# A change to a kernel

A Trainium2 kernel in raw Bass. Each change is traced through the code before it is run; then its result is given, and at the end why.

## The inputs

From the reference program:

~~~python
D_MODEL = 1024
BATCH = 1
SEQ = 512
DEPTH = 1
DEC_BATCH = 1
DEC_SEQ = 1024
PAST_LEN = 128
D_RWKV = 512
RWKV_HEAD = 64
RWKV_HEADS = D_RWKV // RWKV_HEAD
W_LORA = 32
A_LORA = 32
G_LORA = 96
GN_EPS = 64e-5
C_CONV = 512
CONV_W = 31
LN_EPS = 1e-5
N_BRANCHES = 2
N_EXPERTS = 16
D_FF_EXPERT = 1024
CAPACITY_FACTOR = 2
RMS_EPS = 1e-6
RWKV_COLS = 3 * D_RWKV + 2 * W_LORA + 2 * A_LORA + G_LORA
IN_COLS = RWKV_COLS + 2 * C_CONV + N_BRANCHES * D_MODEL
kernel_name = "hybrid_rwkv7_conformer_ec_moe_encoder"
_drawn_inputs = setup_inputs
def setup_inputs(seed: int = 0) -> dict:
    key = jax.random.key(seed)
    ks = jax.random.split(key, 32)
    L, D, E, F = DEPTH, D_MODEL, N_EXPERTS, D_FF_EXPERT
    f32 = jnp.float32
    nrm = lambda k, shape, s: jax.random.normal(k, shape, f32) * s
    return {
        "x_prompt": nrm(ks[0], (BATCH, SEQ, D), 1.0),
        "x_sample": nrm(ks[1], (DEC_BATCH, DEC_SEQ, D), 1.0),
        "norm_mix": 1.0 + nrm(ks[2], (L, D), 0.05),
        "w_in": nrm(ks[3], (L, D, IN_COLS), D ** -0.5),
        "shift_mu_prev": jax.random.uniform(ks[4], (L, RWKV_COLS), f32, 0.0, 0.5),
        "shift_mu_next": jax.random.uniform(ks[5], (L, RWKV_COLS), f32, 0.0, 0.5),
        "decay_w0": jax.random.uniform(ks[6], (L, 2, D_RWKV), f32, -5.0, -1.0),
        "decay_up": nrm(ks[7], (L, 2, W_LORA, D_RWKV), 0.1),
        "iclr_a0": nrm(ks[8], (L, 2, D_RWKV), 0.1),
        "iclr_up": nrm(ks[9], (L, 2, A_LORA, D_RWKV), 0.1),
        "gate_up": nrm(ks[10], (L, G_LORA, D_RWKV), G_LORA ** -0.5),
        "k_k": 0.85 + nrm(ks[11], (L, D_RWKV), 0.05),
        "k_a": 1.0 + nrm(ks[12], (L, D_RWKV), 0.05),
        "r_k": nrm(ks[13], (L, RWKV_HEADS, RWKV_HEAD), 0.1),
        "lnx_w": 1.0 + nrm(ks[14], (L, D_RWKV), 0.05),
        "lnx_b": nrm(ks[15], (L, D_RWKV), 0.02),
        "w_o_rwkv": nrm(ks[16], (L, D_RWKV, D), D_RWKV ** -0.5),
        "dw_kernel": nrm(ks[17], (L, CONV_W, C_CONV), CONV_W ** -0.5),
        "dw_bias": nrm(ks[18], (L, C_CONV), 0.02),
        "conv_ln_w": 1.0 + nrm(ks[19], (L, C_CONV), 0.05),
        "conv_ln_b": nrm(ks[20], (L, C_CONV), 0.02),
        "w_o_conv": nrm(ks[21], (L, C_CONV, D), C_CONV ** -0.5),
        "w_out": nrm(ks[22], (L, D, D), D ** -0.5),
        "norm_ffn": 1.0 + nrm(ks[23], (L, D), 0.05),
        "router_w": nrm(ks[24], (L, D, E), D ** -0.5),
        "router_b": nrm(ks[25], (L, E), 0.01),
        "exp_w_gate": nrm(ks[26], (L, E, D, F), D ** -0.5),
        "exp_w_up": nrm(ks[27], (L, E, D, F), D ** -0.5),
        "exp_w_down": nrm(ks[28], (L, E, F, D), F ** -0.5),
        "norm_final": 1.0 + nrm(ks[29], (D,), 0.05),
    }
def setup_inputs(seed=0):
    import zlib
    import numpy as np
    out = dict(_drawn_inputs(seed))
    spreads = {}
    factors = {'decay_up': 4.592,
     'iclr_a0': 3.725,
     'k_k': 3.644,
     'k_a': 2.898,
     'lnx_w': 3.434,
     'lnx_b': 7.835,
     'dw_bias': 4.051,
     'conv_ln_b': 5.72,
     'router_b': 25.484,
     'conv_ln_w': 3.485,
     'norm_ffn': 2.703}
    for name, (base, spread) in spreads.items():
        noise = np.random.default_rng([zlib.crc32(name.encode()), seed]).standard_normal(out[name].shape)
        drawn = base * np.exp(spread * noise) if base else spread * noise
        out[name] = __import__('jax').numpy.asarray(drawn.astype(out[name].dtype))
    for name, factor in factors.items():
        out[name] = (out[name] * factor).astype(out[name].dtype)
    return out
~~~

## The kernel

This version passes the check below. Parts that the changes do not touch are left out, as marked.

~~~python
import numpy as np
import concourse.bass as bass
from concourse import mybir
from contextlib import ExitStack
F32 = mybir.dt.float32
U32 = mybir.dt.uint32
F32R = mybir.dt.float32r
ALU = mybir.AluOpType
ACT = mybir.ActivationFunctionType
AXIS = mybir.AxisListType
P = 128
D = 1024
KD = D // P
T_PROMPT, T_SAMPLE = 512, 1024
T = T_PROMPT + T_SAMPLE
BLK = 512
NB = T // BLK
DR = 512
HEADS, HD = 8, 64
HP = DR // P
# ... lines 21 to 24 left out
CT = CC // P
# ... lines 26 to 29 left out
CAP = [2 * T_PROMPT // E, 2 * T_SAMPLE // E]
CH = 64
NCH = T // CH
# ... lines 33 to 61 left out
    def put(name, value, at=0):
# ... lines 63 to 71 left out
        after = t[:, None] > t[None, :] if d == 0 else t[:, None] < t[None, :]
# ... lines 73 to 82 left out
    put("eye", np.tile(np.eye(16).reshape(1, 256), (P, 1)))
# ... lines 84 to 91 left out
        self.eng, self.sem, self.base, self.n = eng, sem, 0, 0
# ... lines 93 to 97 left out
    def link(self, ins):
        self.count(ins)
        self.wait()
# ... lines 101 to 113 left out
def allocate(nc, ctx, g):
    g.sb = lambda name, shape, dt=F32: ctx.enter_context(nc.sbuf_tensor(name, shape, dt))
    g.banks = ctx.enter_context(nc.psum_tensor("bank", [P, 8 * BLK], F32))
# ... lines 117 to 119 left out
    def con(name, at=0, n=None, rows=slice(0, P)):
# ... lines 121 to 127 left out
    g.conv_dram = nc.dram_tensor("conv_dram", (P, CT, T), F32).ap()
    g.sg_dram = nc.dram_tensor("sg_dram", (GLORA, T), F32).ap()
    g.features = nc.dram_tensor("features_dram", (2, NCH // 2, P, HP, 8 * CH), F32).ap()
# ... lines 131 to 133 left out
    g.x_dram = nc.dram_tensor("x_dram", (NCH // 2, P, 2 * BASE * BASE), F32).ap()
# ... lines 135 to 148 left out
    for hp, at in enumerate(GROUP_AT):
# ... lines 150 to 173 left out
    for i, at in enumerate(GROUP_AT):
# ... lines 175 to 180 left out
def project(nc, a, g):
    with ExitStack() as ctx:
        sb = lambda name, shape, dt=F32: ctx.enter_context(nc.sbuf_tensor(name, shape, dt))
        sem = nc.alloc_semaphore
# ... lines 185 to 197 left out
        part = [work[:, sum(sizes[:n]):sum(sizes[:n + 1])] for n in range(len(sizes))]
# ... lines 199 to 202 left out
        AR, KB = pairs(part[11]), pairs(part[12])
# ... lines 204 to 215 left out
        squared, halved, summed, logged, rooted, normed = (
            sem(f"p_{n}") for n in ("squared", "halved", "summed", "logged", "rooted", "normed"))
# ... lines 218 to 267 left out
        with nc.Block() as block:
# ... lines 269 to 348 left out
            def _(pe):
                def sums(b):
# ... lines 351 to 353 left out
                    for h in range(2):
# ... lines 355 to 362 left out
                        mm.then_inc(summed, 1)
# ... lines 364 to 401 left out
                def turn(p, j, out):
                    done, src = ((l_a, AR[:, :, 0, :]), (v_b, KB[:, :, 1, :]), (v_k, KB[:, :, 0, :]))[j]
                    pe.wait_ge(done, p + 1)
# ... lines 405 to 450 left out
                pe.wait_ge(rooted, NB)
# ... lines 452 to 462 left out
            def _(pool):
                tt = nc.gpsimd.tensor_tensor
                def low(t):
# ... lines 466 to 503 left out
            def _(act):
# ... lines 505 to 509 left out
                def squares(b, h):
                    act.wait_ge(x_in[b][h], 16)
                    if b == 2:
                        act.wait_ge(summed, h + 1)
                    nc.scalar.activation(square[b][h], x[b][:, 4 * h:4 * h + 4, :], ACT.Square).then_inc(squared, 1)
                def root(b):
                    act.wait_ge(summed, 2 * b + 2)
                    act.wait_ge(normed, KD * b)
# ... lines 518 to 520 left out
                    nc.scalar.activation(inv, inv, ACT.Exp, scale=-0.5).then_inc(rooted, 1)
                def h_top(b):
                    for n in range(4):
                        act.wait_ge(normed, KD * b + 2 * n + 2)
# ... lines 525 to 669 left out
            def _(dve):
                ch = Chain(dve, dve_step)
                tt, ts, stt = nc.vector.tensor_tensor, nc.vector.tensor_scalar, nc.vector.scalar_tensor_tensor
                def fold(b):
                    for h in range(2):
                        dve.wait_ge(squared, 2 * b + h + 1)
                        v = square[b][h]
                        tt(v[:, 0:2, :], v[:, 0:2, :], v[:, 2:4, :], ALU.add).then_inc(halved, 1)
                def low(b, n):
# ... lines 679 to 682 left out
                def scale(b, ks):
                    for k in ks:
                        stt(x[b][:, k, :], x[b][:, k, :], g.v("norm_mix", k), inv, ALU.mult, ALU.mult).then_inc(normed, 1)
# ... lines 686 to 690 left out
                for b in range(NB):
                    dve.wait_ge(rooted, b + 1)
# ... lines 693 to 804 left out
MIX_ORDER = (1, 2, 0)
MIX_TILES = 2 * KD
QT = BLK // P
BASE = 16
BLOCKS = HD // BASE
PITCH = BASE * HD + BASE
def scan(nc, a, g):
    DIRS = range(2)
    L4 = range(HP)
    ROWS = [slice(0, HD), slice(HD, P)]
    LEVELS, AHEAD, RING = 2, 4, 5
    N_PAIRS = NCH // 2
    with ExitStack() as ctx:
        sb = lambda name, shape, dt=F32: ctx.enter_context(nc.sbuf_tensor(name, shape, dt))
        sem = nc.alloc_semaphore
        two = lambda name, shape: [sb(f"{name}{d}", shape) for d in DIRS]
# ... lines 821 to 826 left out
        AR = [[FE[d][s][:, :, 0:2, :] for s in range(2)] for d in DIRS]
        KB = [[FE[d][s][:, :, 2:4, :] for s in range(2)] for d in DIRS]
# ... lines 829 to 835 left out
        XC = many("xc", [P, HP, 2, BASE])
# ... lines 837 to 841 left out
        GB = [sb(f"gb{s}", [P, BASE, BASE]) for s in range(2)]
        XB = [sb(f"xb{s}", [P, BASE, 2, BASE]) for s in range(2)]
        outer, outer_v = sb("outer", [P, BASE, BASE]), sb("outer_v", [P, BASE, BASE])
        cv, lnw, lnb, ya = g.cv, g.lnw, g.lnb, g.ya
        c_sums, c_more, c_inv = ya[0], ya[1], ya[2]
        in_fe = lambda d, s: [FE[d][s][:, q, :, :].rearrange("p x t -> p (x t)") for q in range(QT)]
        yb, vt, sq = in_fe(0, 0), in_fe(1, 0), in_fe(0, 1)
        small = sb("small", [P, 4, QT, HEADS])
        heads = lambda v: v.rearrange("p (h c) -> p h c", c=HD)
        each = lambda v: v.unsqueeze(2).to_broadcast([P, HEADS, HD])
        first_rows = lambda q: slice(MIX_ORDER[0] * BLK + q * P, MIX_ORDER[0] * BLK + (q + 1) * P)
# ... lines 853 to 865 stand in the diff
        a_x, a_g, a_y, a_r = (sems(f"a_{n}") for n in ("x", "g", "y", "r"))
        p_x, p_step, p_c = sems("p_x"), sem("s_p_step"), sem("s_p_c")
        v_step, v_first, v_conv = sem("s_v_step"), sem("s_v_first"), sem("s_v_conv")
        bank = g.bank
# ... lines 870 to 872 left out
        EARLY, LATE = (4, 5), (6, 7)
        FILL = [EARLY, (0, 1), (2, 3)]
        def pair_of(j, part):
            return FILL[(3 * j + part) % 3] if j < AHEAD else EARLY
        def mk(name, at=0, n=None):
            base, full = CON[name]
            return masks[:, base - N_CON + at:base - N_CON + at + (full if n is None else n)]
        def chunk_of(d, i):
            return i if d == 0 else NCH - 1 - i
        def inner(d, i):
            at = i % 2 if d == 0 else 1 - i % 2
            return slice(at * CH, (at + 1) * CH)
# ... lines 885 to 888 left out
        def inverted(eng, m):
            if m == 0:
                eng.wait_ge(v_first, 1)
            else:
                eng.wait_ge(p_c, m)
        def featured(eng, d, i):
            eng.wait_ge(l_f[d][i // 2 % 2], 16 * (i // 4 + 1))
        with nc.Block() as block:
            @block.sync
            def _(sp):
                sp.dma_start(masks[:], a["con"][:, N_CON:N_CON_ALL]).then_inc(mask_in, 16)
                def features(m):
                    for d in DIRS:
                        if m >= 2:
                            sp.wait_ge(m_c[d], 2 * m - 2)
                            sp.wait_ge(a_r[d], 2 * m - 2)
                        c = m if d == 0 else N_PAIRS - 1 - m
                        sp.dma_start(FE[d][m % 2][:].rearrange("p h x t -> p (h x t)"),
                                     g.features[d, c, :, :, :].rearrange("p h c -> p (h c)")).then_inc(l_f[d][m % 2], 16)
# ... lines 908 to 918 left out
                def keys(i):
                    for d in DIRS:
                        if i >= 2:
                            sp.wait_ge(v_f[d], i - 1)
                        rows = slice(chunk_of(d, i) * CH, (chunk_of(d, i) + 1) * CH)
                        sp.dma_start(PRE[d][i % 2][HD:P, :, :].rearrange("p h c -> p (h c)"), g.k_tok[d, rows, :])\
                          .then_inc(l_k[d][i % 2], 16)
                def values(i):
                    for d in DIRS:
                        if i >= 2:
                            sp.wait_ge(m_s[d], i - 1)
                        rows = slice(chunk_of(d, i) * CH, (chunk_of(d, i) + 1) * CH)
                        sp.dma_start(ST[d][i % 2][HD:P, :, :].rearrange("p h c -> p (h c)"), g.v_tok[rows, :])\
                          .then_inc(l_v[d][i % 2], 16)
                def lower(d, i):
                    sp.wait_ge(v_m[d], i + 1)
                    out = g.g_dram[d, i, :].rearrange("(h r e) -> h r e", h=HP, r=2)[:, :, 0:HD * CH]
                    for r in range(2):
                        sp.dma_start(out[:, r, :].rearrange("h (t c) -> t h c", c=CH), ALL[d][i % RING][ROWS[r], :, G_, :])\
                          .then_inc(g_out[d][i % 2], 16)
                def diagonal(i):
# ... lines 940 to 957 stand in the diff
                        at = ((i % 2) * 2 + d) * HEADS * BLOCKS
                        src = g.x_dram[m, at:at + HEADS * BLOCKS, :]
                        sp.dma_start(XC[d][i % 2][:].rearrange("p h x c -> p h (x c)"),
                                     src.rearrange("(h k) (p e) -> (k p) h e", h=HP, p=BASE)).then_inc(l_x[d][i % 2], 16)
                features(0)
                features(1)
                for i in range(2):
                    for d in DIRS:
                        lower(d, i)
                diagonal(0)
                diagonal(1)
                features(2)
                for d in DIRS:
                    lower(d, 2)
                tokens(0)
                inverses(0)
                keys(0)
                values(0)
                compact(0)
                compact(1)
                for d in DIRS:
# ... lines 979 to 984 stand in the diff
                def finished(i):
                    for d in DIRS:
                        for s in range(2):
                            sp.wait_ge(y_out[d][s], 16 * (DONE_AT + 1) // 2)
                    for q in range(QT):
                        if i == 0:
                            sp.wait_ge(c_normed, CT)
                            sp.dma_start(ya[q][:], g.y_dram[0, first_rows(q), :]).then_inc(ya_in[q], 16)
                        else:
                            d = i - 1
                            sp.wait_ge(m_c[d], NCH - 2)
                            sp.wait_ge(a_r[d], NCH - 2)
                            if i == 1:
                                sp.dma_start(yb[q], g.y_dram[1, first_rows(q), :]).then_inc(yb_in[q], 16)
                            else:
# ... lines 1000 to 1017 stand in the diff
                    if i == 1:
# ... lines 1019 to 1029 stand in the diff
                    for s in range(2):
                        sp.wait_ge(y_out[d][s], 16 * NCH // 2)
            @block.tensor
            def _(pe):
                def level_n(d, i, n):
                    s = i % 2
                    if n == 0:
                        if i == 0:
                            pe.wait_ge(v_m[1], AHEAD)
                        pe.wait_ge(p_x[d], i + 1)
# ... lines 1040 to 1044 left out
                    for hp in L4:
                        for r in ROWS:
# ... lines 1047 to 1049 left out
                def level_x(d, i, n):
                    if i == 0 and n == 0:
                        for e in DIRS:
                            pe.wait_ge(v_c[e], AHEAD)
# ... lines 1054 to 1102 left out
                def products(d, j):
# ... lines 1104 to 1109 left out
                    else:
                        for e in DIRS:
                            if j > AHEAD:
                                pe.wait_ge(v_c[e], j)
                                pe.wait_ge(a_g[e], j - AHEAD)
# ... lines 1115 to 1149 left out
                def body(i):
# ... lines 1151 to 1166 left out
                    if pre:
                        products(1, i + AHEAD)
# ... lines 1169 to 1172 left out
                    if pre:
                        products_c(i + AHEAD)
                    if post:
                        state(1, i - 1)
                def conv_sum(ready, value, done):
                    pe.wait_ge(ready, value)
                    for half in range(2):
                        mm = nc.tensor.matmul(c_banks[:, half, :], g.c("ones"), in_half(c_sums[:])[:, half, :],
                                              start=True, stop=True)
                    mm.then_inc(done, 1)
                pe.wait_ge(g.s_const, 32)
                for j in range(AHEAD):
                    for d in DIRS:
                        products(d, j)
# ... lines 1187 to 1195 stand in the diff
                for d in DIRS:
                    full(d, NCH - 1)
                for d in DIRS:
                    state(d, NCH - 1)
            @block.scalar
            def _(act):
# ... lines 1202 to 1239 left out
                def conv_silu(i):
                    act.wait_ge(c_normed, i + 1)
                    nc.scalar.activation(cv[:, i, :], cv[:, i, :], ACT.Silu, bias=g.v("conv_ln_b", i),
                                         scale=g.v("conv_ln_w", i))
                def square(q):
                    act.wait_ge(f_centred, q + 1)
                    act.wait_ge(m_c[0], NCH)
                    act.wait_ge(a_r[0], NCH)
                    nc.scalar.activation(sq[q], ya[q][:], ACT.Square).then_inc(f_squared, 1)
                def root():
                    act.wait_ge(f_summed, QT)
                    nc.scalar.activation(small[:, 2, :, :], small[:, 1, :, :], ACT.Sqrt, bias=g.c("eps", 1, 1),
                                         scale=1.0 / HD).then_inc(f_rooted, 1)
                for j in range(AHEAD):
                    for d in DIRS:
                        receptance(d, j)
                for i in range(NCH):
# ... lines 1257 to 1260 left out
                        for d in DIRS:
                            level_x(d, i, n)
                    for d in DIRS:
                        if i + AHEAD < NCH:
                            receptance(d, i + AHEAD)
# ... lines 1266 to 1276 stand in the diff
                    if i == 21:
                        root()
                for d in DIRS:
                    solved(d, NCH - 1)
                for d in DIRS:
                    out(d, NCH - 1)
                    store(d, NCH - 1)
            @block.gpsimd
            def _(pool):
# ... lines 1286 to 1305 stand in the diff
                    if i >= 2:
                        pool.wait_ge(m_x[d], (i - 2) * LEVELS + 1)
                    own = mk("own", 0, BLOCKS).unsqueeze(1).unsqueeze(3).to_broadcast([P, 2 * HP, BLOCKS, BASE])
# ... lines 1309 to 1318 stand in the diff
                def weigh(q):
                    pool.wait_ge(f_normed, q + 1)
                    tt(ya[q][:], ya[q][:], lnw[:], ALU.mult).then_inc(f_weighed, 1)
                pool.dma_start(lnw[:], a["lnx"][0:1, :].to_broadcast([P, DR])).then_inc(ln_in, 16)
                pool.dma_start(lnb[:], a["lnx"][1:2, :].to_broadcast([P, DR])).then_inc(ln_in, 16)
                pool.wait_ge(mask_in, 16)
                for i in range(2):
                    for d in DIRS:
                        expand(d, i)
                invert(1)
# ... lines 1329 to 1339 stand in the diff
                            shift(q)
                    if i == 22:
                        for q in range(QT):
                            weigh(q)
            @block.vector
            def _(dve):
                tt = nc.vector.tensor_tensor
                ident = mk("ident_pair").unsqueeze(1).to_broadcast([P, HP, HD])
                dve.wait_ge(mask_in, 16)
                for d in DIRS:
                    for par, r in enumerate(ROWS):
                        keep = mk("keep", d * NCH, NCH)[r, :].unsqueeze(2).to_broadcast([HD, NCH, HP])
# ... lines 1352 to 1354 left out
                    for s in range(2):
                        eye = mk("ident_pair")[ROWS[0], :].unsqueeze(1).to_broadcast([HD, HEADS, HD])
                        ins = nc.vector.tensor_copy(PRE[d][s][0:HD, :, :], eye)
# ... lines 1358 to 1371 left out
                def masked_c(d, j):
                    dve.wait_ge(m_c[1], j + 1)
                    lo = pair_of(j, 2)[0]
                    src = banks[HD:P, lo:lo + 2, d * HP * CH:(d + 1) * HP * CH]
                    mask = mk("mask_y", d * HD, HD)[HD:P, :].unsqueeze(1).unsqueeze(1).to_broadcast([HD, HP, 2, HD])
                    tt(PY[d][j % RING][HD:P, :, :].rearrange("p (h r) c -> p h r c", r=2),
                       src.rearrange("p r (h c) -> p h r c", c=CH), mask, ALU.mult).then_inc(v_c[d], 1)
                def levels(d, i):
# ... lines 1380 to 1383 left out
                    tt(NL[d][i % 2][:], ALL[d][i % RING][:, :, G_, :].unsqueeze(1).to_broadcast([P, LEVELS, HP, CH]),
                       level.unsqueeze(2).to_broadcast([P, LEVELS, HP, CH]), ALU.mult).then_inc(v_n[d], 1)
# ... lines 1386 to 1390 left out
                def summed(d, i):
# ... lines 1392 to 1397 left out
                    src = banks[:, LATE[0]:LATE[1] + 1, :].rearrange("p r (h x c) -> p h r x c", x=2, c=CH)
                    for x, add in enumerate((PRE[d][i % 2], PY[d][i % RING])):
                        ins = tt(FU[d][:, :, x, :].rearrange("p (h r) c -> p h r c", r=2), src[:, :, :, x, :],
                                 add[:].rearrange("p (h r) c -> p h r c", r=2), ALU.add)
                    ins.then_inc(v_f[d], 1)
                def carried(d, i):
                    dve.wait_ge(m_s[d], i + 1)
                    end = decay[:, d, chunk_of(d, i), :, :].rearrange("p h r -> p (h r)")
                    tt(ST[d][1 - i % 2][0:HD, :, :], bank[LATE[d]][0:HD, :].rearrange("p (h c) -> p h c", c=HD),
                       end.unsqueeze(2).to_broadcast([HD, HEADS, HD]), ALU.mult).then_inc(v_s[d], 1)
                def invert_first():
                    ch = Chain(dve, v_step)
                    dve.wait_ge(l_g[0], 16 * 4)
                    low, x = GB[0], XB[0][:, :, 1, :]
                    ch.link(tt(x, low[:], mk("eye", 0, BASE * BASE).rearrange("p (r c) -> p r c", c=BASE), ALU.add))
                    for q in range(BASE - 2, 0, -1):
                        right = BASE - 1 - q
                        part = outer_v[:, 0:q, 0:right]
                        ch.link(tt(part, low[:, 0:q, q:q + 1].to_broadcast([P, q, right]),
                                   x[:, q:q + 1, q + 1:BASE].to_broadcast([P, q, right]), ALU.mult))
                        ch.link(tt(x[:, 0:q, q + 1:BASE], x[:, 0:q, q + 1:BASE], part, ALU.add))
                    nc.vector.tensor_copy(XB[0][:, :, 0, :], x.rearrange("p r c -> p c r")).then_inc(v_first, 1)
                ch = Chain(dve, v_conv)
                ts, stt = nc.vector.tensor_scalar, nc.vector.scalar_tensor_tensor
# ... lines 1422 to 1461 stand in the diff
                def variance(q):
                    dve.wait_ge(f_squared, q + 1)
                    nc.vector.tensor_reduce(small[:, 1, q, :], heads(sq[q]), AXIS.X, ALU.add).then_inc(f_summed, 1)
                def extra(q):
                    dve.wait_ge(vt_in[q], 16)
                    tt(heads(vt[q]), heads(vt[q]), each(g.bonus[:, QT * MIX_ORDER[0] + q, :]), ALU.mult).then_inc(f_extra, 1)
                def normalise():
                    dve.wait_ge(f_rooted, 1)
                    ch.link(nc.vector.reciprocal(small[:, 3, :, :], small[:, 2, :, :]))
                    for q in range(QT):
                        tt(heads(ya[q][:]), heads(ya[q][:]), each(small[:, 3, q, :]), ALU.mult).then_inc(f_normed, 1)
                def joined(q):
                    dve.wait_ge(f_weighed, q + 1)
# ... lines 1475 to 1491 stand in the diff
                    for d in DIRS:
                        masked(d, j)
                    for d in DIRS:
                        masked_c(d, j)
                    if j == 1:
                        for d in DIRS:
                            levels(d, 0)
                    if j == 2:
                        invert_first()
# ... lines 1501 to 1507 stand in the diff
                        levels(0, i + 1)
                    aside(i)
                    if post:
                        summed(0, i - 1)
                    if pre:
                        masked(0, i + AHEAD)
# ... lines 1514 to 1517 left out
                    if post:
                        summed(1, i - 1)
                    if pre:
                        masked(1, i + AHEAD)
                    if post:
                        carried(0, i - 1)
                    if pre:
                        for d in DIRS:
                            masked_c(d, i + AHEAD)
                    if post:
                        carried(1, i - 1)
                for d in DIRS:
                    summed(d, NCH - 1)
# ... lines 1531 to 1534 left out
def mixing(nc, a, g):
    SLOTS = MIX_TILES * NB
    SEG = 2 * E
    with ExitStack() as ctx:
        sb = lambda name, shape, dt=F32: ctx.enter_context(nc.sbuf_tensor(name, shape, dt))
        sem = nc.alloc_semaphore
# ... lines 1541 to 1550 left out
        cv, cinv = g.cv, sb("x_cinv", [P, BLK])
        sq = [sb(f"x_sq{i}", [P, BLK]) for i in range(CT)]
        ya, lnw, lnb = g.ya, g.lnw, g.lnb
        yb = [sb(f"x_yb{j}", [P, DR]) for j in range(2)]
# ... lines 1555 to 1573 left out
        y_in, yb_in = [sem(f"x_y_in{j}") for j in range(QT)], [sem(f"x_yb_in{j}") for j in range(2)]
        sg_in, gup_in, cv_in, c_in = (sem(f"x_{n}") for n in ("sg_in", "gup_in", "cv_in", "c_in"))
# ... lines 1576 to 1580 left out
        centred, squared, summed, rooted, normed, extra, done, gate, turned, y_high_done, y_split = (
            sem(f"x_{n}") for n in ("centred", "squared", "summed", "rooted", "normed", "extra", "done", "gate",
                                    "turned", "y_high_done", "y_split"))
        c_mean, c_centred, c_squared, c_var, c_rooted, c_normed, c_silu, c_high_done, c_split = (
            sem(f"x_c_{n}") for n in ("mean", "centred", "squared", "var", "rooted", "normed", "silu", "high_done",
# ... lines 1586 to 1591 left out
        inverted, x_scaled = sem("x_inverted"), sem("x_x_scaled")
# ... lines 1593 to 1609 left out
        with nc.Block() as block:
            @block.sync
            def _(sp):
# ... lines 1613 to 1627 left out
                def load_y(n, q):
                    sp.wait_ge(turned, later(n, q) + 1)
                    sp.dma_start(ya[q][:], g.y_dram[0, rows(n, q), :]).then_inc(y_in[q], 16)
                    sp.dma_start(vt[q][:], g.v_tok[rows(n, q), :]).then_inc(y_in[q], 16)
                def load_yb(n, q):
# ... lines 1633 to 1635 left out
                    sp.dma_start(yb[q % 2][:], g.y_dram[1, rows(n, q), :]).then_inc(yb_in[q % 2], 16)
# ... lines 1637 to 1640 left out
                def load_cv(n):
                    sp.wait_ge(c_split, CT * n)
                    sp.dma_start(cv[:], g.conv_dram[:, :, tok(n)]).then_inc(cv_in, 16)
# ... lines 1644 to 1685 left out
            def _(pool):
                tt = nc.gpsimd.tensor_tensor
                def low(s):
                    pool.wait_ge(w_high_done, s + 1)
                    tt(w_low[s % 2][:], w[s % 2][:], w_high[s % 2][:].bitcast(F32), ALU.subtract).then_inc(w_split, 1)
                def both(n, q):
                    t = later(n, q)
                    pool.wait_ge(y_in[q], 32 * n)
                    pool.wait_ge(yb_in[q % 2], 16 * (t // 2 + 1))
                    tt(ya[q][:], ya[q][:], yb[q % 2][:], ALU.add).then_inc(p_sum, 1)
                def weigh(n, q):
                    t = later(n, q)
                    pool.wait_ge(normed, t + 1)
                    tt(ya[q][:], ya[q][:], lnw[:], ALU.mult).then_inc(p_weighed, 1)
                    pool.wait_ge(extra, t + 1)
                    tt(vt[q][:], vt[q][:], lnb[:], ALU.add).then_inc(p_shifted, 1)
                def conv_low(n, i):
                    pool.wait_ge(c_high_done, CT * n + i + 1)
                    tt(c_low[:, i, :], cv[:, i, :], c_high[:, i, :].bitcast(F32), ALU.subtract).then_inc(c_split, 1)
                def x_norm(n, q):
                    t = QT * n + q
                    pool.wait_ge(x_copied, t + 1)
                    pool.wait_ge(inverted, t + 1)
                    pool.wait_ge(h_stored[q % 2], 16 * (t // 2))
                    tt(h[q % 2][:], x_at(n, q), rs[:, 2, q:q + 1].to_broadcast([P, D]), ALU.mult).then_inc(x_scaled, 1)
                    pool.wait_ge(x_scaled, q + 1)
                    tt(h[q % 2][:], h[q % 2][:], norm[:], ALU.mult).then_inc(h_done, 1)
                pool.dma_start(rw[:], a["router_w"]).then_inc(c_in, 16)
                pool.dma_start(rb[:], a["router_b"].to_broadcast([P, E])).then_inc(c_in, 16)
                pool.dma_start(norm[:], a["norms"][0:1, :].to_broadcast([P, D])).then_inc(c_in, 16)
# ... lines 1716 to 1728 left out
                pool.wait_ge(c_in, 48)
# ... lines 1730 to 1732 left out
            def _(pe):
                def gate_up(n, q):
# ... lines 1735 to 1737 left out
                    if q >= 2:
                        pe.wait_ge(done, QT * n + q - 1)
                    elif n >= 2:
                        pe.wait_ge(*((x_copied, QT * (n - 1)) if q == 0 else (filled, n - 1)))
                    elif n == 1:
                        pe.wait_ge(done, QT * n - 1 + q)
                    nc.tensor.matmul(gate_bank(q)[:], sg[:, cols(q)], gup[:], start=True, stop=True).then_inc(gate, 1)
                def turn(n, q):
                    t = QT * n + q
                    pe.wait_ge(done, t + 1)
# ... lines 1748 to 1778 left out
                def turn_logits(n):
                    pe.wait_ge(lg_copied, n + 1)
                    if n + 1 < NB:
                        pe.wait_ge(done, QT * (n + 2))
# ... lines 1783 to 1789 left out
                def turn_x(n, q):
# ... lines 1791 to 1797 left out
                    else:
                        pe.wait_ge(done, QT * (n + 2))
# ... lines 1800 to 1899 left out
            def _(act):
# ... lines 1901 to 1911 left out
                def conv_squares(n):
                    for i in range(CT):
                        act.wait_ge(c_centred, later(n, i) + 1)
                        if n >= 2:
                            act.wait_ge(summed, QT * (n - 1))
                        nc.scalar.activation(sq[i][:], cv[:, i, :], ACT.Square).then_inc(c_squared, 1)
# ... lines 1918 to 1921 left out
                def conv_silu(n):
                    for i in range(CT):
                        act.wait_ge(c_normed, later(n, i) + 1)
                        nc.scalar.activation(cv[:, i, :], cv[:, i, :], ACT.Silu, bias=g.v("conv_ln_b", i),
                                             scale=g.v("conv_ln_w", i)).then_inc(c_silu, 1)
                def conv_high(n):
                    if n >= 1:
                        act.wait_ge(tiles, MIX_TILES * (n - 1) + KD)
                    for i in range(CT):
                        if n >= 1:
                            act.wait_ge(c_silu, later(n, i) + 1)
                        nc.scalar.activation(c_high[:, i, :], cv[:, i, :], ACT.Copy).then_inc(c_high_done, 1)
                def square(n, q):
                    act.wait_ge(centred, later(n, q) + 1)
                    act.wait_ge(c_var, n)
                    nc.scalar.activation(sq[q][:], ya[q][:], ACT.Square).then_inc(squared, 1)
                def root(n, q):
                    act.wait_ge(summed, later(n, q) + 1)
                    nc.scalar.activation(small[q][:, 2, :], small[q][:, 1, :], ACT.Sqrt, bias=g.c("eps", 1, 1),
                                         scale=1.0 / HD).then_inc(rooted, 1)
# ... lines 1942 to 2023 left out
            def _(dve):
# ... lines 2025 to 2115 left out
                def fill(n):
# ... lines 2117 to 2119 left out
                    else:
                        half = BLK // 2
# ... lines 2122 to 2224 left out
def experts(nc, a, g):
    SLOTS = CAP[0] + CAP[1]
    UNITS, RING = 12, 6
    with ExitStack() as ctx:
        sb = lambda name, shape, dt=F32: ctx.enter_context(nc.sbuf_tensor(name, shape, dt))
        sem = nc.alloc_semaphore
# ... lines 2231 to 2248 left out
        up_done, copied, summed, silu_done, hid_done, hid_high_done, hid_split = (
# ... lines 2250 to 2253 left out
        NT, LAST = T // P, E - 1
        x_out = [w[t // 2][:, (t % 2) * D:(t % 2 + 1) * D] for t in range(NT)]
# ... lines 2256 to 2259 left out
        squared, rooted, inverted, normed = (sem(f"e_{n}") for n in ("squared", "rooted", "inverted", "normed"))
# ... lines 2261 to 2264 left out
        with nc.Block() as block:
# ... lines 2266 to 2314 left out
            def _(pe):
# ... lines 2316 to 2358 left out
                def down(e, f):
# ... lines 2360 to 2369 left out
                    both = hid_parts[:, f, CAP[1]:SLOTS + CAP[0]]
# ... lines 2371 to 2480 left out
            def _(dve):
# ... lines 2482 to 2497 left out
                def tokens_low(e, q):
                    dve.wait_ge(x_high, e * 4 + (q + 1))
                    part = lambda low: xt[:, 2 * q:2 * q + 2, low, :]
# ... lines 2501 to 2529 left out
                def merge(n):
                    dve.wait_ge(gathered, 32)
                    for half in range(2):
                        c = slice(half * BLK, (half + 1) * BLK)
                        src = g.bank[2 + half][:] if n else ye[0][:, c]
# ... lines 2535 to 2564 left out
                def expert(e, more=True):
                    if more:
                        rows(e + 1)
                    for f in range(FT):
                        for side in range(2):
                            dve.wait_ge(copied, e * 2 * FT + (2 * f + side + 1))
                            half = sums[f % 2][:, side, :]
# ... lines 2572 to 2605 left out
def encoder(nc, a):
# ... lines 2607 to 2610 left out
    with ExitStack() as ctx:
        allocate(nc, ctx, g)
        with ExitStack() as mix:
# ... lines 2614 to 2617 left out
            g.gate = ctx.enter_context(nc.sbuf_tensor("gate", [P, 2, E], F32, side="right"))
            g.index = ctx.enter_context(nc.sbuf_tensor("index", [P, 2, E], U32, side="right"))
            share = lambda name, shape: mix.enter_context(nc.sbuf_tensor(name, shape, F32, side="right"))
# ... lines 2621 to 2680 left out
~~~

## The check

Each version is built for the chip and then run in the instruction-level simulator with its race detector on. The run must end, and the outputs must be finite and agree with the reference within bounds. A version can fail by a data race, a semaphore race, a deadlock, NaN or inf, wrong values, a read of memory that it has not written, or a refusal by the build. The simulator fills memory that was never written with NaN and refuses most reads of bytes that still belong to an earlier tile.

## Change 1, to the kernel above

~~~diff
--- before.py
+++ after.py
@@ -853,13 +853,14 @@
         DONE_AT = MIX_ORDER[0] * BLK // CH + BLK // CH - 1
         c_in, c_added, c_sum, c_squared, c_var, c_mean, c_logged, c_rooted, c_normed = (
             sem(f"s_c_{n}") for n in ("in", "added", "sum", "squared", "var", "mean", "logged", "rooted", "normed"))
-        ln_in, f_sum, f_centred, f_squared, f_summed, f_rooted, f_normed, f_extra, f_weighed, f_shifted = (
-            sem(f"s_f_{n}") for n in ("ln_in", "sum", "centred", "squared", "summed", "rooted", "normed", "extra",
+        ln_in, f_centred, f_squared, f_summed, f_rooted, f_normed, f_extra, f_weighed, f_shifted = (
+            sem(f"s_f_{n}") for n in ("ln_in", "centred", "squared", "summed", "rooted", "normed", "extra",
                                       "weighed", "shifted"))
         ya_in, yb_in, vt_in = ([sem(f"s_f_{n}{q}") for q in range(QT)] for n in ("ya_in", "yb_in", "vt_in"))
         mask_in, decayed = sem("s_mask_in"), sem("s_decayed")
         l_f, l_t, l_k, l_v, l_x, y_out = (sems4(n) for n in ("l_f", "l_t", "l_k", "l_v", "l_x", "y_out"))
         g_out = sems4("g_out")
+        l_g_last = sem("s_l_g_last")
         l_g, x_out = [sem(f"s_l_g{s}") for s in range(2)], [sem(f"s_x_out{s}") for s in range(2)]
         m_g, m_f, m_s, m_ab, m_c, m_n, m_x = (sems(f"m_{n}") for n in ("g", "f", "s", "ab", "c", "n", "x"))
         v_t, v_f, v_m, v_c, v_s, v_n = (sems(f"v_{n}") for n in ("t", "f", "m", "c", "s", "n"))
@@ -940,18 +941,24 @@
                     m = i // 2
                     if m >= 2:
                         inverted(sp, m - 2)
+                    done = l_g_last if i == NCH - 1 else l_g[m % 2]
                     for d in DIRS:
                         sp.wait_ge(g_out[d][i % 2], 32 * (i // 2 + 1))
                         at = ((i % 2) * 2 + d) * HEADS * BLOCKS
                         src = g.g_dram[d, i, :].rearrange("(k e) -> k e", e=PITCH)[:, 0:BASE * CH]
                         sp.dma_start(GB[m % 2][at:at + HEADS * BLOCKS, :, :],
-                                     src.rearrange("k (p w) -> k p w", w=CH)[:, :, 0:BASE]).then_inc(l_g[m % 2], 16)
-                def inverses(m):
-                    inverted(sp, m)
-                    sp.dma_start(g.x_dram[m, :, :], XB[m % 2][:].rearrange("p r x c -> p (r x c)")).then_inc(x_out[m % 2], 16)
+                                     src.rearrange("k (p w) -> k p w", w=CH)[:, :, 0:BASE]).then_inc(done, 16)
+                def inverses(m, half=None):
+                    if half is None:
+                        inverted(sp, m)
+                    else:
+                        sp.wait_ge(p_c, m + half)
+                    r = slice(0, P) if half is None else ROWS[half]
+                    sp.dma_start(g.x_dram[m, r, :], XB[m % 2][r, :, :, :].rearrange("p r x c -> p (r x c)"))\
+                      .then_inc(x_out[m % 2], 16)
                 def compact(i):
                     m = i // 2
-                    sp.wait_ge(x_out[m % 2], 16 * (m // 2 + 1))
+                    sp.wait_ge(x_out[m % 2], 16 * (m // 2 + (2 if i == NCH - 1 else 1)))
                     for d in DIRS:
                         if i >= 2:
                             sp.wait_ge(p_x[d], i - 1)
@@ -979,6 +986,7 @@
                     lower(d, 3)
                 diagonal(2)
                 diagonal(3)
+                features(3)
                 tokens(1)
                 keys(1)
                 values(1)
@@ -1000,18 +1008,19 @@
                                 sp.dma_start(vt[q], g.v_tok[first_rows(q), :]).then_inc(vt_in[q], 16)
                 for i in range(NCH):
                     if i == 0:
+                        for d in DIRS:
+                            lower(d, AHEAD)
                         inverses(1)
                         compact(2)
-                        sp.dma_start(cv[:], g.conv_dram[:, :, MIX_ORDER[0] * BLK:(MIX_ORDER[0] + 1) * BLK]).then_inc(c_in, 16)
                     if 1 <= i and i + AHEAD - 1 < NCH:
                         diagonal(i + AHEAD - 1)
-                    if i % 2 == 1 and i >= 3 and i + 1 < NCH:
+                    if i % 2 == 1 and 3 <= i < NCH - 3:
                         inverses((i + 1) // 2)
                     if i % 2 == 0 and i >= 4:
                         compact(i + 1)
                     if 1 <= i < NCH - 1:
                         tokens(i + 1)
-                    if i % 2 == 0 and i + AHEAD + 2 < NCH:
+                    if i % 2 == 0 and 2 <= i < NCH - AHEAD - 2:
                         features((i + AHEAD + 2) // 2)
                     if i % 2 == 1 and i >= 3 and i + 1 < NCH:
                         compact(i + 1)
@@ -1019,11 +1028,15 @@
                         compact(3)
                     if 1 <= i < NCH - 1:
                         keys(i + 1)
-                    if i + AHEAD < NCH:
+                    if 1 <= i < NCH - AHEAD:
                         for d in DIRS:
                             lower(d, i + AHEAD)
                     if 1 <= i < NCH - 1:
                         values(i + 1)
+                    if i == 2:
+                        sp.dma_start(cv[:], g.conv_dram[:, :, MIX_ORDER[0] * BLK:(MIX_ORDER[0] + 1) * BLK]).then_inc(c_in, 16)
+                    if i in (NCH - 4, NCH - 3):
+                        inverses(N_PAIRS - 1, i - NCH + 4)
                     if DONE_AT + 2 <= i < DONE_AT + 5:
                         finished(i - DONE_AT - 2)
                 for d in DIRS:
@@ -1187,9 +1200,9 @@
                     products_c(j)
                 for i in range(NCH):
                     body(i)
-                    if i == 2:
+                    if i == 4:
                         conv_sum(c_added, 1, c_sum)
-                    if i == 6:
+                    if i == 8:
                         conv_sum(c_squared, 1, c_var)
                 for d in DIRS:
                     solve(d, NCH - 1)
@@ -1266,11 +1279,11 @@
                         if i >= 1:
                             out(d, i - 1)
                             store(d, i - 1)
-                    if i == 7:
+                    if i == 9:
                         conv_root()
-                    if i in (10, 11):
+                    if i in (12, 13):
                         for k in range(2):
-                            conv_silu(2 * (i - 10) + k)
+                            conv_silu(2 * (i - 12) + k)
                     if i == 20:
                         for q in range(QT):
                             square(q)
@@ -1286,20 +1299,25 @@
                 ch = Chain(pool, p_step)
                 tt = nc.gpsimd.tensor_tensor
                 eye = mk("eye", 0, BASE * BASE).rearrange("p (r c) -> p r c", c=BASE)
-                def invert(m):
+                def invert(m, half=None):
                     s = m % 2
-                    pool.wait_ge(l_g[s], 16 * 4 * (m // 2 + 1))
+                    r = slice(0, P) if half is None else ROWS[half]
+                    if half is None:
+                        pool.wait_ge(l_g[s], 16 * 4 * (m // 2 + 1))
+                    else:
+                        pool.wait_ge(l_g[s] if half == 0 else l_g_last, 16 * (4 * (m // 2) + 2) if half == 0 else 32)
                     if m >= 2:
                         pool.wait_ge(x_out[s], 16 * (m // 2))
-                    low, x = GB[s], XB[s][:, :, 1, :]
-                    ch.link(tt(x, low[:], eye, ALU.add))
+                    n = r.stop - r.start
+                    low, x, scratch = GB[s][r, :, :], XB[s][r, :, 1, :], outer[r, :, :]
+                    ch.link(tt(x, low, eye[r, :, :], ALU.add))
                     for q in range(BASE - 2, 0, -1):
                         right = BASE - 1 - q
-                        part = outer[:, 0:q, 0:right]
-                        ch.link(tt(part, low[:, 0:q, q:q + 1].to_broadcast([P, q, right]),
-                                   x[:, q:q + 1, q + 1:BASE].to_broadcast([P, q, right]), ALU.mult))
+                        part = scratch[:, 0:q, 0:right]
+                        ch.link(tt(part, low[:, 0:q, q:q + 1].to_broadcast([n, q, right]),
+                                   x[:, q:q + 1, q + 1:BASE].to_broadcast([n, q, right]), ALU.mult))
                         ch.link(tt(x[:, 0:q, q + 1:BASE], x[:, 0:q, q + 1:BASE], part, ALU.add))
-                    nc.gpsimd.tensor_copy(XB[s][:, :, 0, :], x.rearrange("p r c -> p c r")).then_inc(p_c, 1)
+                    nc.gpsimd.tensor_copy(XB[s][r, :, 0, :], x.rearrange("p r c -> p c r")).then_inc(p_c, 1)
                 def expand(d, i):
                     s = i % 2
                     pool.wait_ge(l_x[d][s], 16 * (i // 2 + 1))
@@ -1309,10 +1327,6 @@
                     tt(X0[d][s][:].rearrange("p h x (b c) -> p (h x) b c", c=BASE),
                        XC[d][s][:].rearrange("p h x c -> p (h x) c").unsqueeze(2).to_broadcast([P, 2 * HP, BLOCKS, BASE]),
                        own, ALU.mult).then_inc(p_x[d], 1)
-                def both(q):
-                    pool.wait_ge(ya_in[q], 16)
-                    pool.wait_ge(yb_in[q], 16)
-                    tt(ya[q][:], ya[q][:], yb[q], ALU.add).then_inc(f_sum, 1)
                 def shift(q):
                     pool.wait_ge(f_extra, q + 1)
                     tt(vt[q], vt[q], lnb[:], ALU.add).then_inc(f_shifted, 1)
@@ -1329,11 +1343,13 @@
                 for i in range(1, NCH - 1):
                     for d in DIRS:
                         expand(d, i + 1)
-                    if i % 2 == 0 and i + 2 < NCH:
+                    if i % 2 == 0 and i + 4 < NCH:
                         invert((i + 2) // 2)
-                    if i == 19:
-                        for q in range(QT):
-                            both(q)
+                    if i in (19, 20):
+                        for d in DIRS:
+                            pool.wait_ge(p_x[d], i + 2)
+                        invert(N_PAIRS - 1, i - 19)
+                        pool.wait_ge(p_c, N_PAIRS - 1 + i - 19)
                     if i == 21:
                         pool.wait_ge(ln_in, 32)
                         for q in range(QT):
@@ -1422,40 +1438,42 @@
                 square_of = lambda i: tt(c_more[:], cv[:, i, :], cv[:, i, :], ALU.mult)
                 gather = lambda: tt(c_sums[:], c_sums[:], c_more[:], ALU.add)
                 def conv(i):
-                    if i == 2:
+                    if i == 4:
                         dve.wait_ge(c_in, 16)
                         ch.count(tt(c_sums[:], cv[:, 0, :], cv[:, 1, :], ALU.add))
                         ch.link(tt(c_more[:], cv[:, 2, :], cv[:, 3, :], ALU.add))
                         gather().then_inc(c_added, 1)
-                    if i == 4:
+                    if i == 6:
                         ch.wait()
                         for k in range(CT):
                             ch.count(tt(cv[:, k, :], cv[:, k, :], c_inv[:], ALU.add))
-                    if i == 5:
+                    if i == 7:
                         ch.wait()
                         ch.count(tt(c_sums[:], cv[:, 0, :], cv[:, 0, :], ALU.mult))
                         ch.link(square_of(1))
                         ch.link(gather())
-                    if i == 6:
+                    if i == 8:
                         for k in (2, 3):
                             ch.link(square_of(k))
                             if k == 2:
                                 ch.link(gather())
                         gather().then_inc(c_squared, 1)
-                    if i == 9:
+                    if i == 11:
                         dve.wait_ge(c_rooted, 1)
                         for k in range(CT):
                             tt(cv[:, k, :], cv[:, k, :], c_inv[:], ALU.mult).then_inc(c_normed, 1)
                 def conv_read(i):
                     dve.wait_ge(m_n[1], i * LEVELS + 1)
-                    if i == 3:
+                    if i == 5:
                         dve.wait_ge(c_sum, 1)
                         ch.count(ts(in_half(c_inv[:]), c_banks, -1.0 / CC, None, ALU.mult))
-                    if i == 7:
+                    if i == 9:
                         dve.wait_ge(c_var, 1)
                         ts(in_half(c_inv[:]), c_banks, 1.0 / CC, None, ALU.mult).then_inc(c_mean, 1)
                 def centre(q):
-                    dve.wait_ge(f_sum, q + 1)
+                    dve.wait_ge(ya_in[q], 16)
+                    dve.wait_ge(yb_in[q], 16)
+                    ch.link(tt(ya[q][:], ya[q][:], yb[q], ALU.add))
                     ch.link(nc.vector.tensor_reduce(small[:, 0, q, :], heads(ya[q][:]), AXIS.X, ALU.add))
                     stt(heads(ya[q][:]), each(small[:, 0, q, :]), -1.0 / HD, heads(ya[q][:]), ALU.mult, ALU.add)\
                         .then_inc(f_centred, 1)
@@ -1475,17 +1493,16 @@
                     dve.wait_ge(f_shifted, q + 1)
                     tt(ya[q][:], ya[q][:], vt[q], ALU.add)
                 def aside(i):
-                    if i < 10:
+                    if i <= 11:
                         conv(i)
                     if i in (19, 20):
                         for q in range(2):
                             centre(2 * (i - 19) + q)
-                    if i in (20, 21):
-                        for q in range(2):
-                            extra(2 * (i - 20) + q)
                     if i == 21:
                         for q in range(QT):
                             variance(q)
+                        for q in range(QT):
+                            extra(q)
                     if i == 22:
                         normalise()
                 for j in range(AHEAD):
@@ -1501,7 +1518,7 @@
                 for i in range(NCH):
                     post, pre = i >= 1, i + AHEAD < NCH
                     level_n(0, i, 0)
-                    if i in (3, 7):
+                    if i in (5, 9):
                         conv_read(i)
                     level_n(1, i, 0)
                     if i + 1 < NCH:
~~~

### Trace

1. The hunks in order.
- Semaphores: `f_sum` removed, `l_g_last` added (net zero).
- sp `diagonal(23)` increments `l_g_last`; `inverses` gains `half`; `compact(23)` waits for one more 16 on `x_out[1]`.
- sp preamble: `features(3)` before `tokens(1)`.
- sp loop: `lower(d, 4)` first at i=0, cv load moved to the end of i=2, `inverses` range cut, the last pair stored by halves at i=20 and 21.
- PE: `conv_sum` at 4 and 8. ACT: `conv_root` at 9, `conv_silu` at 12 and 13.
- Pool: `invert` by halves on GB[1], XB[1], outer; `both` removed; last pair inverted at i=19 and 20.
- DVE: conv steps shifted by 2, `centre` does the ya+yb add, `extra` all at 21, `conv_read` at 5 and 9.

2. Constants. T=1536, so NCH=24 and N_PAIRS=12. DONE_AT = 512/64 + 8 - 1 = 15, so `finished` runs at i=17, 18, 19. HEADS*BLOCKS must be 8*4=32 rows per (chunk, direction): chunk 22 fills GB[1] rows 0-31 and 32-63, chunk 23 rows 64-95 and 96-127. So `ROWS[0]` holds exactly chunk 22 and `ROWS[1]` chunk 23.

3. Do the loads of the last pair meet the right counts? l_g[1] serves m=1,3,5,7,9: 5*64=320. `diagonal(22)` adds 32, giving 352; `16 * (4 * (m // 2) + 2)` with m=11 is 16*22=352, and no further increment reaches that semaphore, since `diagonal(23)` uses `done = l_g_last`, two DMAs, 32. The Trainium skill's DMA page warns that two DMAs in flight on one semaphore can fill a count early; here each wait asks for the full total of all issued, so no partial sum meets it. `diagonal(22)` follows `inverted(sp, 9)`, p_c>=9, by which Pool had passed its 320 wait.

4. Pool p_c. `invert(1)` gives 1. The loop condition `i + 4 < NCH` admits even i=2..18, so m=2..10, p_c=10. At i=19 half 0 gives 11, at i=20 half 1 gives 12. sp waits `p_c, m + half`: 11 and 12. These match. The added self wait `p_c, N_PAIRS - 1 + i - 19` is 11, then 12, both already issued. The p_x waits: expand(j) leaves p_x=j+1; at i=19 expand(20) leaves 21 = i+2; at i=20, 22. All are reachable.

5. XB[1] overwrite. Both halves wait `x_out[s], 16 * (m // 2)` = 80, the five stores m=1,3,5,7,9. By the second half `inverses(11, 0)` may be reading XB rows 0-63, while half 1 writes rows 64-127: disjoint. outer is also sliced by r. Each op is linked through `ch.link`, so the Pool core ordering hazard does not arise, and partitions do not cross.

6. Stores and compaction. `inverses` at odd 3..19 gives m=2..10. `inverses(11, 0)` is issued at the end of i=20, x_out[1] to 96. `compact(22)` at i=21 waits 16*(5+1)=96. Could the second half's increments fill that? `inverses(11, 1)` stands at the end of i=21, after that wait on the same sequencer, so it is not yet issued. `compact(23)` at i=22 waits 16*(5+2)=112. It reads x_dram[11] rows 64-127, the second store. Closed by order and counts.

7. Cycle check at the tail. sp 19 issues diagonal(22), inverses(10), compact(20), lower(23). lower(23) needs v_m=24, from DVE i=19 `masked(d, 23)`, after `aside(19)`, which waits ya_in and yb_in from sp 17 and 18: earlier on sp. Pool 19 expands 20 from compact(20), then inverts on diagonal(22). sp 20 diagonal(23) needs lower(23); compact(21) needs p_x>=20, from Pool 18; inverses(11,0) needs Pool 19. Pool 20 needs compact(21) and diagonal(23), both before inverses(11,0) on sp. sp 21 compact(22) needs p_x>=21; keys(22) needs v_f>=21, from DVE 21. DVE 21 waits f_squared, from ACT 20, and vt_in, from sp 19. inverses(11,1) needs Pool 20 only. Pool 21 expands 22, then `shift` waits f_extra from DVE 21. No ring of waits.

8. Cycle check at the start. `features(3)` waits m_c[d]>=4 and a_r[d]>=4: `products_c(3)` and `receptance(d, 3)`, both in preambles. DVE between needs `invert_first`, l_g[0]>=64, from diagonal(0) and (1), already issued. It overwrites FE[d][1] pair 1 behind the same waits as when it stood at i=0. Loop `2 <= i < 18` then gives features(4)..(11): none lost, none double.

9. `lower(d, 4)` ahead of `inverses(1)` and `compact(2)`: it needs v_m>=5, so DVE i=0 and PE body(0), with features(2), tokens 0 and 1, compact(0) and (1), all issued. expand(2), the consumer of compact(2), sits at Pool i=1. So body(0) does not depend on it in the printed lines; the interior of `body` is left out. g_out[d][0] reaches 96 for diagonal(4); the earlier wait of 64 was passed in the preamble. Later lowers 5..23 come from i=1..19.

10. cv and the convolution. The load issues at sp i=2; `conv(4)` waits c_in. sums at 4, conv_sum after body(4), conv_read(5), subtract at 6, squares at 7 and 8, conv_sum after body(8), conv_read(9), conv_root at ACT 9, `conv(11)` waits c_rooted, `aside` admits `i <= 11`. conv_silu at 12 and 13 uses `2 * (i - 12) + k`, 0..3. Every stage moves by two, keeping parity and neighbours. The definition of c_banks is left out; pair_of is EARLY for every j>=4, so bodies 4 and 8 repeat the bank use of 2 and 6. finished(0) waits c_normed for 4 before overwriting ya[0..2], still met at DVE 11.

11. `centre` takes over the add. Removed with `both`: ya_in and yb_in waits on Pool, f_sum. The new lines `dve.wait_ge(ya_in[q], 16)` and `yb_in[q]` stand on DVE. `ch.link` counts and waits before the reduce, which answers the skill's warning that DVE's DRAIN does not make a same-engine read after write safe. stt follows another link. No printed line reads f_sum any more.

12. `extra` at 21 for all q: vt_in guards the data; `shift` waits f_extra q+1; f_extra increments in q order. normalise reads ya after f_squared, which follows f_centred.

13. Operands: `GB[s][r, :, :]`, `XB[s][r, :, 1, :]`, `eye[r, :, :]` and outer all begin at partition 0 or 64, SBUF only, and broadcasts use n=64 or 128 to match. The skill states no bar to GpSimd on 64 partitions. No space grows.

14. Weighing: no fault follows from the printed lines. The riskiest new access is the split read of x_dram[11] by `compact(22)`, closed by its 96 wait standing before `inverses(N_PAIRS - 1, i - NCH + 4)` at i=21. The unseen bodies leave some residue. The forecast is that the version passes.

Verdict before the run: it passes the check (chance of passing: 87 in 100).

### Result

The version passed the check. It also gave the right result on a Trainium2 chip.

## Why change 1 passed

A near version failed with a data race:

~~~text
RaceCondition: Serialization hazard (Pool instruction with Q7 core 4 reading SBUF partitions 64-79 then Pool instruction with Q7 core 0 reading SBUF partitions 64-79): the earlier instruction is Pool instruction #522 and engine Pool is only synchronized with Pool instructions through #519 when the current instruction issues; two Q7 cores both reading, or both writing, the same 16 SBUF partitions at the same time can corrupt data and hang the Pool engine (seen on trn2 hardware). Make the Pool engine wait for the earlier instruction's completion before it issues the current one.
Earlier instruction:
[cut]
~~~

From that version to this one:

~~~diff
--- before.py
+++ after.py
@@ -1347,5 +1347,8 @@
                         invert((i + 2) // 2)
                     if i in (19, 20):
+                        for d in DIRS:
+                            pool.wait_ge(p_x[d], i + 2)
                         invert(N_PAIRS - 1, i - 19)
+                        pool.wait_ge(p_c, N_PAIRS - 1 + i - 19)
                     if i == 21:
                         pool.wait_ge(ln_in, 32)
~~~

The fragile place is where Pool instructions change their start partition. `expand` and the whole-tile `invert(m)` start at partition 0, so partitions 64-79 belong to Q7 core 4. `invert(N_PAIRS - 1, 1)` works on `ROWS[1]`, which starts at 64, so core 0 takes those partitions.

The Trainium skill's GPSIMD page says consecutive Pool instructions are no barrier between the cores. The message adds the deciding rule: two cores both reading, or both writing, the same 16 partitions is itself a hazard, so different buffers do not help.

The near version lacked both added waits. Its message names core 4, then core 0, reading 64-79, with Pool synchronized only through #519. The earlier #522 is likely the second `expand(d, 21)`, with half 1's first `tt` as the current instruction.

`pool.wait_ge(p_x[d], i + 2)` requires 22 for both directions at i=20, so both expands have completed before that `tt` issues. In the other direction, half 1's final `tensor_copy` is not linked; `pool.wait_ge(p_c, N_PAIRS - 1 + i - 19)` requires 12 before `expand(d, 22)` returns to start 0. The failure without only that second wait is not run.

The trace in hindsight. The forecast was right, but the trace missed the real risk. Step 4 recounted both deciding waits (22 and 12) only as reachable, not as protection.

Step 5 is false: "Each op is linked through `ch.link`". The final `tensor_copy` has only `.then_inc(p_c, 1)`, and `expand` only `.then_inc(p_x[d], 1)`. Its "Pool core ordering hazard does not arise" is also false: partitions 64-79 pass from core 4 in `expand` to core 0 in half 1 and back in `expand(d, 22)`; the added `p_x` waits close the first change and the `p_c` wait the second.

Step 13 saw the start at 64 but closed on "states no bar". Step 14 named the `x_dram` read as riskiest; the near run failed at the core change instead.

Steps 9 and 10 leaned on left-out lines of `body` and the definition of `c_banks`; the pass settles those for the simulator.

To carry over. When a Pool instruction is split so that a part starts at another partition, recount which Q7 core serves each 16 partitions. Check that Pool waits for completion at both changes of start, even between instructions that only read those partitions.
